# A change to a kernel

A Trainium2 kernel in Tile. Each change is traced through the code before it is run; then its result is given, and at the end why.

## The inputs

From the reference program:

~~~python
D_MODEL = 1024
BATCH = 1
SEQ = 512
DEPTH = 1
CHUNK = 64
CONV_CH = D_MODEL
CONV_WIDTH = 31
SG_WIDTH = D_MODEL
SG_HEADS = 8
SG_HEAD_DIM = SG_WIDTH // SG_HEADS
SG_BLOCK = 128
N_GROUPS = 4
EXPERTS_PER_GROUP = 8
N_EXPERTS = N_GROUPS * EXPERTS_PER_GROUP
TOP_K = 2
D_EXPERT = D_MODEL // 2
EXPERT_BLOCK = 256
IN_COLS = 2 * CONV_CH + 2 * SG_WIDTH + 2 * D_MODEL
EPS = 1e-6
DEPTH_2 = 2
N_META = 16
MIX_WIDTH = D_MODEL
ATTN_WIDTH = MIX_WIDTH // 2
CONV_WIDTH_2 = MIX_WIDTH - ATTN_WIDTH
HEAD_DIM = 64
N_Q_HEADS = ATTN_WIDTH // HEAD_DIM
N_KV_HEADS = 2
GROUP = N_Q_HEADS // N_KV_HEADS
KV_WIDTH = N_KV_HEADS * HEAD_DIM
CONV_GROUPS = 8
CONV_K = 3
WINDOW = 128
BLOCK = 128
LEAD_PAD = BLOCK - N_META
ROPE_THETA = 500000.0
ROT_DIM = HEAD_DIM // 4
D_FF = 4 * D_MODEL
IN_WIDTH = ATTN_WIDTH + 2 * KV_WIDTH + 3 * CONV_WIDTH_2
_drawn_inputs = setup_inputs
def setup_inputs(seed=0):
    out = dict(first_inputs(seed))
    for name, value in second_inputs(seed + 1).items():
        if name != "x":
            out[name + "_2"] = value
    return out
def setup_inputs(seed=0):
    import zlib
    import numpy as np
    out = dict(_drawn_inputs(seed))
    spreads = {}
    factors = {'sg_ln_g': 8.712,
     'b_sg': 18.482,
     'b_router_group': 50.854,
     'b_router_expert': 31.675,
     'sinks_2': 8.0,
     'conv_b': 3.312,
     'conv_ln_g': 5.864,
     'conv_ln_b': 6.898,
     'b_conv_out': 2.813,
     'sg_ln_b': 23.046,
     'b_sg_out': 3.339,
     'b_out': 3.79,
     'norm_ffn_g': 5.009}
    for name, (base, spread) in spreads.items():
        noise = np.random.default_rng([zlib.crc32(name.encode()), seed]).standard_normal(out[name].shape)
        drawn = base * np.exp(spread * noise) if base else spread * noise
        out[name] = __import__('jax').numpy.asarray(drawn.astype(out[name].dtype))
    for name, factor in factors.items():
        out[name] = (out[name] * factor).astype(out[name].dtype)
    return out
~~~

## The kernel

This version passes the check below. Parts that the changes do not touch are left out, as marked.

~~~python
from collections import deque
from contextlib import ExitStack
import numpy as np
import concourse.bacc as _bacc
import concourse.bass as bass
import concourse.tile as tile
from concourse import mybir
from concourse.bass import ds
from concourse.bass_utils import run_bass_kernel_spmd
F32 = mybir.dt.float32
F32R = mybir.dt.float32r
BF16 = mybir.dt.bfloat16
I32 = mybir.dt.int32
AF = mybir.ActivationFunctionType
ALU = mybir.AluOpType
AX = mybir.AxisListType
PSUM = bass.MemoryType.PSUM
D = 1024
KC = 8
T = 512
NT = 4
EPS = 1e-6
TAPS = 31
UNIT = 1024
NE = 32
NSTAT = 2
NHEAVY = 6
# ... lines 28 to 34 stand in the diff
        self.at, n = {}, 0
        for name, w in spec:
            self.at[name] = (n, w)
            n += w
        self.n = n
C1 = Cols([
    ("g_mix", 8), ("b_a1", 8), ("b_a2", 8), ("b_u", 8), ("b_ga", 8), ("b_gb", 8),
    ("conv_b", 8), ("cln_g", 8), ("cln_b", 8), ("b_co", 8), ("b_so", 8), ("b_out", 8),
    ("g_ffn", 8), ("g_fin", 8), ("g_sg", 8), ("conv_w", 8 * TAPS),
])
CS = Cols([
    ("ident", 128), ("tri", 128), ("ii", 64), ("eye32", 32), ("iota64", 64), ("iota128", 128), ("iota32", 32),
    ("g4", 4), ("e8", 8), ("sort", 32), ("cap", 32), ("off", 1), ("pid", 1), ("p64", 1),
])
C2 = Cols([("pre", 8), ("post", 8), ("mpre", 8), ("mpost", 8), ("ag", 4), ("cg", 4), ("cw", 12)])
class Stream:
    def __init__(self, nc, raw, parts, ahead):
        self.nc, self.raw, self.parts, self.ahead = nc, raw, parts, ahead
        self.todo, self.ready, self.split = deque(), deque(), 0
        self.late, self.lag = deque(), False
    def plan(self, *sources):
        self.todo.extend((s, True) for s in sources)
    def plan_raw(self, *sources):
        self.todo.extend((s, False) for s in sources)
    def _emit(self):
        nc = self.nc
        src, cut = self.todo.popleft()
        src = src() if callable(src) else src
        w = self.raw.tile([128, UNIT], F32, tag="raw", name="raw")
        nc.sync.dma_start(w, src)
        if not cut:
            self.ready.append((w, None))
            return
        hi = self.parts.tile([128, UNIT], F32R, tag="whi", name="whi")
        lo = self.parts.tile([128, UNIT], F32R, tag="wlo", name="wlo")
        nc.scalar.activation(hi, w, AF.Copy)
        self.late.append((lo, w, hi))
        if not self.lag:
            self.lower()
        self.ready.append((hi, lo))
        self.split += 1
    def lower(self):
        while self.late:
            lo, w, hi = self.late.popleft()
            self.nc.vector.tensor_tensor(lo, w, hi.bitcast(F32), op=ALU.subtract)
    def begin(self, n, parts):
        src, m = [self.todo.popleft()[0] for _ in range(n)], UNIT // parts
        w = [self.raw.tile([128, UNIT], F32, tag="raw", name="raw") for _ in range(n)]
        for _ in range(n):
            self.ready.append((self.parts.tile([128, UNIT], F32R, tag="whi", name="whi"),
                               self.parts.tile([128, UNIT], F32R, tag="wlo", name="wlo")))
            self.split += 1
        pieces = [(i, slice(j * m, j * m + m)) for j in range(parts) for i in range(n)]
        self.cuts = deque((w[i], self.ready[i], s) for i, s in pieces)
        return [lambda i=i, s=s: self.nc.sync.dma_start(w[i][:, s], src[i][:, s]) for i, s in pieces]
    def cut(self, n):
        for _ in range(n):
            w, (hi, lo), s = self.cuts.popleft()
            self.nc.scalar.activation(hi[:, s], w[:, s], AF.Copy)
            self.nc.vector.tensor_tensor(lo[:, s], w[:, s], hi[:, s].bitcast(F32), op=ALU.subtract)
    def get(self, ahead=None):
        self.prefetch(1 + (self.ahead if ahead is None else ahead))
        u = self.ready.popleft()
        if u[1] is not None:
            self.split -= 1
        return u
    def prefetch(self, n):
        while self.todo and (not self.ready or self.split < n and len(self.ready) - self.split < 6):
            self._emit()
class Kernel:
    def __init__(self, tc, a, dbg=None):
        self.tc, self.nc, self.a, self.dbg = tc, tc.nc, a, dbg or {}
        self.bg = deque()
    def run_bg(self, n):
        while n > 0 and self.bg:
            n -= self.bg.popleft()()
    def split(self, hi, lo, src):
        self.nc.scalar.activation(hi, src, AF.Copy)
        self.nc.vector.tensor_tensor(lo, src, hi.bitcast(F32), op=ALU.subtract)
    def mm3(self, out, whi, wlo, xhi, xlo, first, last):
# ... lines 115 to 177 left out
    def chunk(self, name, dt=F32):
        return self.ck.tile([128, T], dt, tag="ck", bufs=39, name=name)
    def bank(self, name, shape=(128, T)):
        return self.ps.tile(list(shape), F32, tag="bank", bufs=8, name=name)
    def block1(self, x1):
        nc, tc, a, ws = self.nc, self.tc, self.a, self.ws
        chunk, bank, col = self.chunk, self.bank, self.col
# ... lines 185 to 209 left out
        held = []
# ... lines 211 to 234 left out
        with ExitStack() as es:
            rp = es.enter_context(tc.tile_pool(name="rp1", bufs=1, side="right", reuse_waits="tile"))
            def tmp(name, dt=F32):
                return rp.tile([128, T], dt, tag="tmp", bufs=5, name=name)
            def small(name):
                return rp.tile([128, NT], F32, tag="small", bufs=4, name=name)
            act(rp.tile([128, 1], F32, name="soon"), self.eps, AF.Sqrt)
# ... lines 242 to 244 left out
            loads = [lambda c=c: nc.sync.dma_start(x1[c], a["xT"][c]) for c in range(KC)]
# ... lines 246 to 250 left out
            for c in range(KC):
                if c in (0, 4):
                    ws.cut(1)
                hi, lo = chunk("gh", F32R), chunk("gl", F32R)
                act(hi, x1[c], AF.Copy, scale=col("g_mix", c))
# ... lines 256 to 258 left out
                act(sq[c], x1[c], AF.Square)
                stt(lo, x1[c], col("g_mix", c), hi.bitcast(F32), op0=ALU.mult, op1=ALU.subtract)
# ... lines 261 to 266 left out
            rsb = chunk("rsb")
# ... lines 268 to 273 left out
            def rms_rows(diag):
# ... lines 275 to 277 left out
                act(rp.tile([128, 1], F32, name="early"), self.eps, AF.Sigmoid)
                bg.extend((1.3, lambda c=c: normed(c)) for c in range(KC))
                bg.append(first.pop())
            def normed(c):
                n, hl = tmp("xn"), (chunk("xnh", F32R), chunk("xnl", F32R))
                stt(n, x1[c], col("g_mix", c), rsb, op0=ALU.mult, op1=ALU.mult)
# ... lines 284 to 288 left out
            wst = rp.tile([128, 8, 128], F32, name="wst")
            rows = {}
            ones_r = rp.tile([2, 128], F32R, name="ones_r")
            act(ones_r, self.ones[:2], AF.Copy)
            ypad = TAPS - 1
            A, y = [None] * KC, x1
            def padded(name):
                return rp.tile([128, T + ypad], F32, tag="A", bufs=KC, name=name)
            def tap(c, i):
                s = A[c][:, i:i + T]
# ... lines 299 to 348 left out
            def cn_out(c):
                tt(y[c], y[c], state["r"], op=ALU.mult)
                act(y[c], y[c], AF.Silu, bias=col("cln_b", c), scale=col("cln_g", c))
                yn.append((chunk("yh", F32R), chunk("yl", F32R)))
# ... lines 353 to 371 left out
            for c in range(KC):
# ... lines 373 to 401 left out
                if c == 4:
                    for h in range(2):
                        def row(i, n=1):
                            return bass.AP(tensor=a["rows"].tensor, offset=a["rows"].offset + i * D + h * T, ap=[[0, n], [1, T]])
                        rows["v", h] = chunk("bv")[:2], chunk("bvh", F32R)[:2], chunk("bvl", F32R)[:2]
                        nc.gpsimd.dma_start(rows["v", h][0], row(0, 2))
                        for i in (1, 2):
                            rows[i, h] = chunk("sgr")[:2]
# ... lines 410 to 417 left out
            st = rp.tile([128, NT, 2, 6], F32, name="st")
            for h in range(2):
# ... lines 420 to 435 left out
                for t in range(NT):
                    v[t][h] = chunk("v")
# ... lines 438 to 441 left out
            mv = rp.tile([128, NT, 2], F32, name="mv")
# ... lines 443 to 457 left out
            sgb = [chunk("sgb") for _ in range(2)]
# ... lines 459 to 465 left out
            for c in range(KC):
                p = bank("p")
                products([p], xn)
                uc = chunk("u")
# ... lines 470 to 484 left out
            def head(h):
# ... lines 486 to 494 left out
                s[h] = chunk("sh", F32R), chunk("sl", F32R)
                lag(*s[h], sv)
            mixb = []
            def gate_b(c):
                p = bank("p")
                products([p], xn)
                mixb.append(chunk("gb") if c < 6 else padded("gb")[:, :T])
# ... lines 502 to 519 left out
            for c in range(KC):
                p = bank("p")
                products([p], xn)
                ga.append(chunk("ga"))
# ... lines 524 to 528 left out
            def conv_out(c, p):
                stt(ga[c], p, col("b_co", c), ga[c], op0=ALU.add, op1=ALU.mult)
                tt(mixb[c], mixb[c], ga[c], op=ALU.add)
                mix.append((chunk("mh", F32R), chunk("ml", F32R)))
# ... lines 533 to 541 left out
    def mixed(self, x1, mix, rp, rt):
        nc = self.nc
        wr = rp.tile([128, KC, 4 + NE], F32, name="wr")
        nc.sync.dma_start(wr, self.a["wr"])
        x = []
        for c in range(KC):
            x.append(self.chunk("x0"))
            nc.sync.dma_start(x[c], self.a["xT"][c])
        acc, hg = self.chunk("acc"), [None] * KC
        tok = rt.tile([128, NT, D], F32, name="tok")
        pl = [self.bank("pl") for _ in range(NT)]
        def tokens(c):
# ... lines 554 to 556 left out
            p = self.bank("pt")
# ... lines 558 to 565 left out
        for c in range(KC):
# ... lines 567 to 571 left out
            nc.vector.scalar_tensor_tensor(x1[c], p, self.col("b_out", c), x[c], op0=ALU.add, op1=ALU.add)
            hg[c] = self.chunk("hg")
            nc.vector.tensor_scalar(hg[c], x1[c], self.col("g_ffn", c), None, op0=ALU.mult)
            if c == 0:
                nc.scalar.activation(acc, x1[c], AF.Square)
            else:
                sq = self.chunk("sq")
                nc.scalar.activation(sq, x1[c], AF.Square)
                nc.vector.tensor_tensor(acc, acc, sq, op=ALU.add)
                tokens(c - 1)
            if c == KC - 2:
                nc.scalar.activation(rp.tile([128, 1], F32, name="warm"), self.eps, AF.Sqrt)
# ... lines 584 to 590 left out
    def router(self, acc, tok, pl, rp):
        nc, a = self.nc, self.a
        V, tt = nc.vector, nc.vector.tensor_tensor
        def new(name, *shape, dt=F32, pool=None):
            return (pool or rp).tile([128] + list(shape), dt, name=name)
        def keep(name, *shape, dt=F32):
            return new(name, *shape, dt=dt, pool=self.cp)
        def first(name, vals, m, iota, n):
            e = new(name + "_e", NT, n)
            tt(e, vals, m[:, :, None].to_broadcast([128, NT, n]), op=ALU.is_equal)
            io = iota[:, None, :].to_broadcast([128, NT, n])
            tt(e, e, io, op=ALU.mult)
# ... lines 603 to 605 left out
            tt(o, io, i[:, :, None].to_broadcast([128, NT, n]), op=ALU.is_equal)
# ... lines 607 to 616 left out
        for h in range(2):
            for t in range(NT):
                hh[t][h] = self.chunk("hh", F32R)
                nc.scalar.activation(hh[t][h], tok[:, t, h * 512:h * 512 + 512], AF.Copy, scale=r[:, t:t + 1])
        self.hh, self.hl = hh, hl
        def lower(h):
            for t in range(NT):
                hl[t][h] = self.chunk("hl", F32R)
# ... lines 625 to 642 left out
        A = []
# ... lines 644 to 647 left out
        A = [t.rearrange("p t g e -> p t (g e)") for t in A]
# ... lines 649 to 670 left out
        gt = [self.chunk("gt") for _ in range(2)]
# ... lines 672 to 706 left out
        def rows():
# ... lines 708 to 710 left out
            rwT = self.chunk("rwT")
# ... lines 712 to 722 left out
        def keys():
# ... lines 724 to 733 left out
            for i in range(2):
                kd.append(self.chunk("kd"))
                self.diag(kd[i], self.key[i], self.TT)
        def keys_rows(i):
            pb, kb = self.bank("pb"), self.chunk("keyb")
# ... lines 739 to 811 left out
    def setup(self, g):
        blocks, table = self.groups[g], self.rwp if g else self.rw
        nb = len(blocks)
        P = []
        for i in range(2):
            pt = self.chunk("P", F32R)[:, :2 * nb * 128].rearrange("p (t n) -> p t n", t=2)
            for b, ps in enumerate(blocks):
                n = len(ps)
                m = 128 // n
                io = self.cst("iota128", m)
                self.nc.vector.tensor_tensor(
                    pt[:, :, b * 128:b * 128 + 128].rearrange("p t (q j) -> p t q j", q=n),
                    io[:, None, None, :].to_broadcast([128, 2, n, m]),
                    table[:, 2 * i:2 * i + 2, ps[0]:ps[0] + n, None].to_broadcast([128, 2, n, m]), op=ALU.is_equal)
            P += [pt[:, 0], pt[:, 1]]
        self.xg[g] = [[self.chunk("xg", F32R) for _ in range(4)] for _ in blocks]
        self.onehot[g] = P
    def gather(self, g, *cs):
        blocks, P = self.groups[g], self.onehot[g]
        n = 128 * len(blocks)
        pg = [self.bank("pg") for _ in cs]
        for s, src in enumerate((self.hh, self.hl)):
            for p, c in zip(pg, cs):
                for t in range(NT):
                    self.nc.tensor.matmul(p[:, s * n:s * n + n], src[t][c // 4][:, (c % 4) * 128:(c % 4) * 128 + 128],
                                          P[t], start=t == 0, stop=t == NT - 1)
        for p, c in zip(pg, cs):
            for b, ps in enumerate(blocks):
                q = len(ps)
                dst = self.xg[g][b][c // 2].rearrange("p (c q s j) -> p c q s j", c=2, q=q, s=2)[:, c % 2]
                view = p[:, :2 * n].rearrange("p (s b q j) -> p b q s j", s=2, b=len(blocks), q=q)[:, b]
                self.nc.scalar.activation(dst, view, AF.Copy)
    def experts(self, x1, rp, rest):
        nc, ws = self.nc, self.ws
        V, mm = nc.vector, nc.tensor.matmul
        groups, xg, onehot = self.groups, self.xg, self.onehot
        wsl, hs, made = {}, {}, {}
        def setup_weights(g):
            table = self.rwp if g else self.rw
            pw = self.bank("pw")
            for b, ps in enumerate(groups[g]):
                m = 128 // len(ps)
                for q, p in enumerate(ps):
                    for t in range(NT):
                        mm(pw[q * m:q * m + m, b:b + 1], onehot[g][t][:, b * 128 + q * m:b * 128 + q * m + m].bitcast(F32),
                           table[:, t, NE + p:NE + p + 1], start=t == 0, stop=t == NT - 1)
            wsl[g] = rp.tile([128, 2], F32, tag="wsl", bufs=4, name="wsl")
            V.tensor_copy(wsl[g][:, :len(groups[g])], pw[:, :len(groups[g])])
        def gu(g, b, q, fill):
            pg, pu = self.bank("gate"), self.bank("up")
            light = len(groups[g][b]) == 2
            for j in range(8):
                hi, lo = ws.get()
                po = (pg, pu)[j % 2]
                for kk in range(2):
                    c = 2 * (j // 2) + kk
                    xt, s = xg[g][b][c // 2], slice(kk * 512, kk * 512 + 512)
                    if light:
                        xh = xt[:, kk * 256 + q * 128:kk * 256 + q * 128 + 128]
                    else:
                        xh, xl = xt[:, kk * 256:kk * 256 + 128], xt[:, kk * 256 + 128:kk * 256 + 256]
                    mm(po, xh, hi[:, s], start=c == 0, stop=False)
                    mm(po, xh, lo[:, s], start=False, stop=c == KC - 1 and light)
                    if not light:
                        mm(po, xl, hi[:, s], start=False, stop=c == KC - 1)
                fill(j)
            gs, us = self.chunk("gs"), self.chunk("us")
            nc.scalar.activation(gs, pg, AF.Copy)
            V.tensor_copy(us, pu)
            return gs, us
        def hidden(g, b, q, gs, us):
            light = len(groups[g][b]) == 2
            m, eye = (64, self.cst("ii")) if light else (128, self.ident)
            if light:
                t = self.bank("gT")
                pt = [t[:, :256], t[:, 256:]]
            else:
                pt = [self.bank("gT"), self.bank("uT")]
            for src, dst in zip((gs, us), pt):
                for f in range(4):
                    mm(dst[:, f * m:(f + 1) * m], src[:, f * 128:(f + 1) * 128], eye, start=True, stop=True)
# ... lines 893 to 910 stand in the diff
                if final and k == 3:
                    ws.prefetch(LATE)
                for h in range(2):
                    for q in range(n):
                        i = (h + q) % 2
                        mm(py[i][q * m:q * m + m], hs[g, b, q][:, k * m:k * m + m], w[q][:, i * 512:i * 512 + 512],
                           start=k == 0, stop=k == 3)
                slot(n)
            ys, wc = [], wsl[g][:, b:b + 1]
            for h in range(2):
                yh = rp.tile([128, T], F32R, tag="y", bufs=12, name="yh")
                yl = rp.tile([128, T], F32R, tag="y", bufs=12, name="yl")
                nc.scalar.activation(yh, py[h], AF.Copy, scale=wc)
                V.scalar_tensor_tensor(yl, py[h], wc, yh.bitcast(F32), op0=ALU.mult, op1=ALU.subtract)
                ys.append((yh, yl))
            return ys, pt
        def combine(batch, c):
            pc = self.bank("pc")
            last = len(batch) - 1
            for n, (ys, pt) in enumerate(batch):
                yh, yl = ys[c // 4]
                s = slice((c % 4) * 128, (c % 4) * 128 + 128)
                mm(pc, yh[:, s], pt, start=n == 0, stop=False)
                mm(pc, yl[:, s], pt, start=False, stop=n == last)
            V.tensor_tensor(x1[c], x1[c], pc, op=ALU.add)
        class Spread:
            def __init__(self):
                self.pieces, self.left, self.credit = deque(), 1, 0.0
            def put(self, pieces, slots, wait):
                self.pieces.extend(pieces)
                self.left, self.credit, self.wait = slots, 0.0, wait
            def slot(self, n=1):
                if self.pieces:
                    self.left -= n
                    self.wait -= n
                    if self.wait < 0:
                        self.credit += n * len(self.pieces) / max(self.left + n, 1)
                        self.run(int(self.credit + 1e-6))
            def run(self, n):
                for _ in range(min(n, len(self.pieces))):
                    self.credit -= 1
                    self.pieces.popleft()()
        gathers, combines = Spread(), Spread()
        def slot(n=1):
            gathers.slot(n)
            combines.slot(n)
        def later(batch):
            if batch:
                combines.run(99)
                combines.put([lambda c=c: combine(batch, c) for c in range(KC)], 32, 4)
        rest = deque(rest)
        batch, prev = [], None
        steps = self.steps(groups)
        n_gu = 0
        for i, (kind, g, b, q) in enumerate(steps):
            if kind == "down":
                final = i == len(steps) - 1
                if final:
                    later(batch)
                    batch = []
                    combines.run(len(combines.pieces) - 5)
# ... lines 972 to 983 stand in the diff
                if g + 1 < len(groups):
                    self.setup(g + 1)
                    ahead = sum(8 for s in steps[i:] if s[0] == "gu" and s[1] == g)
                    ahead += sum(4 * len(groups[s[1]][s[2]]) for s in steps[i:] if s[0] == "down" and s[1] < g)
                    ahead += sum(4 * len(ps) for ps in groups[g][:-1])
                    gathers.put([lambda g=g, c=c: self.gather(g + 1, c) for c in range(KC)]
                                + [lambda g=g: setup_weights(g + 1)], ahead - 1, 1)
                if n_gu == 1:
                    rest.appendleft(lambda: setup_weights(0))
            def fill(j):
                if j == 1 and prev:
                    hidden(*prev)
                if rest and (n_gu or j in (3, 5, 7)) and j > 1:
                    rest.popleft()()
                slot()
            prev = (g, b, q) + gu(g, b, q, fill)
            n_gu += 1
    def overflow(self, x1, rp):
        nc, tc = self.nc, self.tc
        V, mm = nc.vector, nc.tensor.matmul
        tt, ts, stt = V.tensor_tensor, V.tensor_scalar, V.scalar_tensor_tensor
        ctr = rp.tile([128, 1], F32, name="ctr")
        V.memset(ctr, 0.0)
        n = nc.values_load(self.ntot[0:1, 0:1], min_val=0, max_val=NE + 16)
        with tc.For_i(0, n, 1):
            def new(name, *shape, dt=F32):
                return rp.tile([128] + list(shape), dt, name=name)
            d, m, kk = new("od", NE), new("om", NE), new("ok", NE)
            ts(d, self.oov, ctr, -1.0, op0=ALU.subtract, op1=ALU.mult)
            tt(m, self.nov, d, op=ALU.is_gt)
            stt(m, d, 0.0, m, op0=ALU.is_ge, op1=ALU.mult)
            stt(kk, self.cst("iota32"), float(KEY), self.cst("cap"), op0=ALU.mult, op1=ALU.add)
            stt(kk, d, 128.0, kk, op0=ALU.mult, op1=ALU.add)
            key, ef, ei = new("okey", 1), new("oef", 1), new("oei", 1, dt=I32)
            stt(kk, kk, 1.0, m, op0=ALU.mult, op1=ALU.mult, accum_out=key)
            stt(m, m, 1.0, self.eo, op0=ALU.mult, op1=ALU.mult, accum_out=ef)
# ... lines 1020 to 1026 stand in the diff
                s = slice(t * 128, t * 128 + 128)
                k0, k1 = (self.key[i][:, t:t + 1] for i in range(2))
                w0, w1 = (self.wts[i][:, t:t + 1] for i in range(2))
                ts(P[:, s], io, k0, None, op0=ALU.is_equal)
                stt(P[:, s], io, k1, P[:, s], op0=ALU.is_equal, op1=ALU.add)
                ts(Pw[:, s], io, k0, w0, op0=ALU.is_equal, op1=ALU.mult)
                ts(Pt[:, s], io, k1, w1, op0=ALU.is_equal, op1=ALU.mult)
            tt(Pw, Pw, Pt, op=ALU.add)
            pw = self.bank("pw")
            for t in range(NT):
                mm(pw[:, 0:1], Pw[:, t * 128:t * 128 + 128], self.ones[:, 0:1], start=t == 0, stop=t == NT - 1)
            wc = new("owc", 1)
            V.tensor_copy(wc, pw[:, 0:1])
            xs = []
            for q in range(2):
                p = self.bank("pg")
                for j in range(4):
                    o = p[:, j * 128:j * 128 + 128]
                    for t in range(NT):
                        for i, src in enumerate((self.hh, self.hl)):
                            mm(o, src[t][q][:, j * 128:j * 128 + 128].bitcast(F32), P[:, t * 128:t * 128 + 128],
                               start=t + i == 0, stop=t + i == NT)
                xs.append(self.chunk("ox"))
                V.tensor_copy(xs[q], p)
            pgu = [self.bank("gate"), self.bank("up")]
            def weights(j, h):
                w = self.chunk("ow")
                nc.sync.dma_start(w, self.a["we"][ds(e, 1), j].rearrange("o p n -> (o p) n")[:, h * 512:h * 512 + 512])
                return w
            for j in range(8):
                for h in range(2):
                    c = 2 * (j // 2) + h
                    mm(pgu[j % 2], xs[c // 4][:, (c % 4) * 128:(c % 4) * 128 + 128], weights(j, h),
                       start=c == 0, stop=c == KC - 1)
            gus, pT = [], []
            for i in range(2):
                gus.append(self.chunk("ogu"))
                V.tensor_copy(gus[i], pgu[i])
                pT.append(self.bank("oT"))
                for f in range(4):
                    mm(pT[i][:, f * 128:f * 128 + 128], gus[i][:, f * 128:f * 128 + 128], self.ident, start=True, stop=True)
            hid = self.chunk("oh")
            nc.scalar.activation(hid, pT[0], AF.Silu)
            tt(hid, hid, pT[1], op=ALU.mult)
            py = [self.bank("y0"), self.bank("y1")]
            for k in range(4):
                for h in range(2):
                    mm(py[h], hid[:, k * 128:k * 128 + 128], weights(8 + k, h), start=k == 0, stop=k == 3)
            base = new("obase", 1)
            ts(base, self.cst("pid"), key, None, op0=ALU.add)
            PT = self.chunk("oPT")
            ts(PT, self.keyb[0], base, None, op0=ALU.is_equal)
            stt(PT, self.keyb[1], base, PT, op0=ALU.is_equal, op1=ALU.add)
            ys = [self.chunk("oy") for _ in range(2)]
            for h in range(2):
                ts(ys[h], py[h], wc, None, op0=ALU.mult)
            for c in range(KC):
                pc = self.bank("pc")
                mm(pc, ys[c // 4][:, (c % 4) * 128:(c % 4) * 128 + 128], PT, start=True, stop=True)
                tt(x1[c], x1[c], pc, op=ALU.add)
    NM = 16
    N2 = 528
    MID = 272
    T2 = ([(0, 16), (16, 128), (144, 128)], [(272, 128), (400, 128)])
    def chunk2(self, name, dt=F32):
        return self.c2.tile([128, self.N2], dt, tag="c2", bufs=42, name=name)
    def pair(self, name):
        return self.p2.tile([128, 2, 512], F32, tag="mm", bufs=3, name=name)
    def b2(self, name):
        return self.p2.tile([128, 512], F32, tag="b", bufs=2, name=name)
    def half(self, meta, hf):
        return slice(self.MID, self.N2) if hf else slice(0 if meta else self.NM, self.MID)
    def tiles2(self, meta, hf):
        return self.T2[hf][(0 if meta or hf else 1):]
    def cols2(self, meta):
        return slice(0 if meta else self.NM, self.N2)
    def whole(self, ps, meta):
        if meta:
            n = self.N2 // 2
            return ps[:, :, :n], lambda t: t.rearrange("p (a n) -> p a n", a=2)
# ... lines 1107 to 1181 left out
    class Chain:
        def __init__(self, k, mean, meta, cols=None):
            self.k, self.mean, self.meta, self.cols = k, mean, meta, cols
            self.acc = [k.c2.tile([128, k.MID], F32, tag="acc", bufs=4, name="acc") for _ in range(2)]
# ... lines 1186 to 1191 left out
        def add(self, hf, src):
# ... lines 1193 to 1198 left out
            sq = k.c2.tile([128, k.MID], F32, tag="sq", bufs=2, name="sq")
# ... lines 1200 to 1202 left out
        def stats(self, hf):
# ... lines 1204 to 1206 left out
            pr, r = k.b2("pr"), k.c2.tile([128, 4], F32, tag="r", bufs=6, name="r")
# ... lines 1208 to 1221 left out
        def diag(self, hf, r, tiles):
            k, nc = self.k, self.k.nc
            self.d[hf] = d = k.c2.tile([128, k.MID], F32, tag="d", bufs=2, name="d")
# ... lines 1225 to 1238 left out
        def squares(k, r, meta):
            out, o = [], 0 if meta else 1
            for n in (3 - o, 2):
                t = k.c2.tile([128, 4], F32, tag="pw", bufs=4, name="pw")
# ... lines 1243 to 1246 left out
        def powers(self):
            k, nc = self.k, self.k.nc
            out = []
            for hf in range(2):
# ... lines 1251 to 1253 left out
                t = [k.c2.tile([128, 4], F32, tag="pw", bufs=4, name="pw") for _ in range(2)]
# ... lines 1255 to 1272 left out
    def block2(self, h, out):
# ... lines 1274 to 1294 left out
        of, op = C1.at["g_fin"][0], C2.at["pre"][0]
# ... lines 1296 to 1361 left out
        for l in range(2):
# ... lines 1363 to 1404 left out
            vtok, vmeta = self.chunk2("vtok"), self.c2.tile([128, 128], F32, tag="vm", bufs=1, name="vm")
# ... lines 1406 to 1421 left out
            yA = self.c2.tile([128, 4, N2], F32, tag="yA", bufs=1, name="yA")
            class Tile:
                pass
            def scores(u, j):
                if j == 0:
                    u.S, u.pT = [[None] * 2 for _ in range(2)], {}
                    u.sm = self.c2.tile([128, 4, 4, 2], F32, tag="sm", bufs=3, name="sm")
# ... lines 1429 to 1475 left out
            def tile(t):
                u = Tile()
                u.nq, u.q0 = 128, NM + t * 128
                u.k0 = 0 if t == 0 else u.q0 - 128
                u.ncol = 144 if t == 0 else 256
                u.m0 = 256 - u.ncol
                own = vtok[:, t * 128:t * 128 + 128]
                if t == 0:
                    u.blocks = [(0, NM, vmeta), (NM, 128, own)]
                else:
                    u.blocks = [(0, 128, vtok[:, t * 128 - 128:t * 128]), (128, 128, own)]
                return u
# ... lines 1488 to 1706 left out
    on = (d < 16)[:, None]
# ... lines 1708 to 1730 left out
def pack(i):
# ... lines 1732 to 1735 left out
    cols = lambda v: v.reshape(-1, 128).T
    o = {}
    o["xT"] = np.ascontiguousarray(f("x")[0].T.reshape(KC, 128, T))
# ... lines 1739 to 1769 left out
    o["metaT"] = f("meta_tokens_2").T.reshape(KC, 128, 16)
# ... lines 1771 to 1790 left out
def body(tc, a):
    nc = tc.nc
    with ExitStack() as es:
        k = Kernel(tc, a)
        cp = es.enter_context(tc.tile_pool(name="cp", bufs=1))
        raw = es.enter_context(tc.tile_pool(name="raw", bufs=8))
        parts = es.enter_context(tc.tile_pool(name="parts", bufs=5))
# ... lines 1798 to 1808 left out
        with ExitStack() as e1:
            k.ck = e1.enter_context(tc.tile_pool(name="ck", bufs=1))
            k.ps = e1.enter_context(tc.tile_pool(name="ps", bufs=1, space=PSUM))
            mix = k.block1(x2)
            with tc.tile_pool(name="rs", bufs=1, side="right", reuse_waits="tile") as rs:
                with tc.tile_pool(name="rt", bufs=1, side="right", reuse_waits="tile") as rt:
# ... lines 1815 to 1817 left out
                with tc.tile_pool(name="rp", bufs=1, side="right", reuse_waits="tile") as rp:
                    k.experts(x2, rp, rest)
        k.c2 = es.enter_context(tc.tile_pool(name="c2", bufs=1, reuse_waits="tile"))
        k.p2 = es.enter_context(tc.tile_pool(name="p2", bufs=1, space=PSUM, reuse_waits="tile"))
        k.block2(h, a["out"])
def kernel(**inputs):
# ... lines 1824 to 1826 left out
    a["out"] = nc.dram_tensor("out_0", [KC, 128, T], F32, kind="ExternalOutput").ap()
# ... lines 1828 to 1830 left out
    return np.ascontiguousarray(r.results[0]["out_0"].reshape(D, T).T)[None]
~~~

## The check

Each version is built for the chip and then run in the instruction-level simulator with its race detector on. The run must end, and the outputs must be finite and agree with the reference within bounds. A version can fail by a data race, a semaphore race, a deadlock, NaN or inf, wrong values, a read of memory that it has not written, or a refusal by the build. The simulator fills memory that was never written with NaN and refuses most reads of bytes that still belong to an earlier tile. Tile gives a tile its slot at its first write; tiles of one tag take their slots in the order in which the code first writes them, while other ready work may be reordered; a deadlock over slots is found when the kernel is built. The race detector takes semaphore waits and drains, with what follows from them, as order. Queue order serves between TensorE's matmuls and transposes, except in the row-tile case below; on another engine it does not order a compute instruction's write after an earlier compute instruction's read, whatever the distance. It also counts as data races, when nothing orders them, two engines on one PSUM bank and 32-partition quadrant, reads included; two matmuls from different row tiles of one tiling mode into one bank and quadrant; and two Pool instructions in which different Q7 cores both read or both write the same 16 partitions, the cores being counted from each operand's start partition. A wait on an engine's compute instruction covers its earlier compute instructions. Most reads of SBUF or PSUM bytes last written under another tensor's name are refused, padding included.

## Change 1, to the kernel above

~~~diff
--- before.py
+++ after.py
@@ -28,7 +28,7 @@
 KEY = 1024
 EARLY = 3
 STEP = 0.66
-LATE = 2
+LATE = 4
 LOWER = 3
 class Cols:
     def __init__(self, spec):
@@ -893,18 +893,18 @@
             h = hs[g, b, q] = self.chunk("hs")[:, :4 * m]
             nc.scalar.activation(h, pt[0], AF.Silu)
             V.tensor_tensor(h, h, pt[1], op=ALU.mult)
-        def to_tokens(g, b):
+        def to_tokens(g, b, final):
             ps = groups[g][b]
             base = rp.tile([128, 1], F32, tag="base", bufs=2, name="base")
             V.tensor_scalar(base, self.cst("pid" if len(ps) == 1 else "p64"), float(ps[0] * KEY), None, op0=ALU.add)
-            pt = self.chunk("PT", F32R)
+            pt = rp.tile([128, T], F32R, tag="y", bufs=12, name="PT") if final else self.chunk("PT", F32R)
             V.tensor_scalar(pt, self.keyb[0], base, None, op0=ALU.is_equal)
             V.scalar_tensor_tensor(pt, self.keyb[1], base, pt.bitcast(F32), op0=ALU.is_equal, op1=ALU.add)
             return pt
         def down(g, b, final):
             n = len(groups[g][b])
             m = 128 // n
-            pt = to_tokens(g, b)
+            pt = to_tokens(g, b, final)
             py = [self.bank("y0"), self.bank("y1")]
             for k in range(4):
                 w = [ws.get(0 if final else None)[0] for _ in range(n)]
@@ -972,12 +972,14 @@
                     hidden(*prev)
                     combines.run(len(combines.pieces) - 3)
                 batch.append(down(g, b, final))
+                if final:
+                    combines.run(99)
+                    self.overflow(x1, rp)
                 if len(batch) == 2 or final:
                     later(batch)
                     batch = []
                 if final:
                     combines.run(99)
-                    self.overflow(x1, rp)
                 continue
             if n_gu == 1 or n_gu > 1 and b == q == 0:
                 gathers.run(99)
@@ -1020,7 +1022,7 @@
             V.tensor_copy(ei, ef)
             ts(ctr, ctr, 1.0, None, op0=ALU.add)
             e = nc.sync.value_load(ei[0:1, 0:1], min_val=0, max_val=NE - 1)
-            io = rp.tile([128,128], F32, tag="y", bufs=12, name="oio")
+            io = self.chunk("oio")[:, :128]
             ts(io, self.cst("iota128"), key, None, op0=ALU.add)
             P, Pw, Pt = self.chunk("oP"), self.chunk("oPw"), self.chunk("oPt")
             for t in range(NT):
~~~

### Trace

1. Hunks, in order.
- `LATE` goes from 2 to 4: the depth of `ws.prefetch(LATE)` in the final `down`; tags `raw` (8 slots), `whi` and `wlo` (5 each).
- `to_tokens` takes `final`: the final `PT` moves from tag `ck` (39 slots) to tag `y` (12 slots) of `rp`, still [128, 512] F32R.
- `down` passes `final` on.
- `combines.run(99)` and `self.overflow` now run before `later(batch)` of the final batch; `x1`, tags `y`, `ck`, `bank`.
- `io` in `overflow` moves from tag `y` to `self.chunk("oio")[:, :128]`.

2. Prefetch depth. `ws.get(0)` calls `prefetch(1)`. At `k == 3`, `prefetch(4)` emits while `self.split < 4` and fewer than 6 uncut units are ready.
- Can `whi` run out? At most 4 split units stand ready. The `down` units are taken as `ws.get(...)[0]` and given to `mm` beside the F32 `hs`, which matches uncut F32 `raw` tiles, so they hold no `whi`. Four of 5 slots suffice.
- Their readers come in `block2`, after the loop, so all four pairs are held across `For_i`. `overflow` loads through `self.chunk("ow")` and asks `parts` for nothing.
- `raw`: the `k == 3` units (n ≤ 2) are read by matmuls traced after the prefetch. Four cut units add 4 tiles, released by `activation(hi, w)` and the subtract in `lower`: 6 of 8. If `lag` defers the subtract, the 4 stay held, still within 8.
- The plan of units and the setting of `lag` are left out.

3. Tag `y` at the final step. Each `down` takes 4 tiles (`yh`, `yl`, twice), so a batch of two blocks holds 8.
- `later(batch)` at the final step first runs `combines.run(99)`, which traces the readers of every older batch, then queues at most one batch.
- That queued batch holds at most 8 tiles. The final `down` adds `PT` (1) and `ys` (4): 8 + 1 + 4 = 13 against 12 slots. Does the thirteenth write stall for ever?
- Combines of the queued batch: 8 pieces; after `run(len - 5)` c = 0..2 have run, and `run(len - 3)` runs c = 3, 4. `combine` reads `ys[c // 4]`, so c = 0..3 are the last readers of the h = 0 tiles.
- Those four tiles (two per block) have all readers traced before `down`. Live count: 4 + 1 + 4 = 9.
- The old readers need no new `y` tile, only `pc` banks and `x1`. The wait for a slot therefore ends.

4. First write of the new `PT`. `V.tensor_scalar(pt, self.keyb[0], base, ...)` writes all [128, 512] under this name before the `scalar_tensor_tensor` reads `pt.bitcast(F32)`. VectorE writes SBUF, the dtype is unchanged, and 2 KiB per partition equals the `yh` size, so the tag does not grow.

5. Order around the loop. After the final `down`, `combines.run(99)` traces the remaining pieces, which ends the older batch. `overflow` follows, then `later(batch)` queues 8 combines and the second `run(99)` traces them.
- `x1[c]` receives the same addends in another order: the overflow terms, then the final block. `overflow` reads `hh`, `hl`, `key`, `keyb`, `wts`, and touches `x1` only in `tt(x1[c], x1[c], pc, op=ALU.add)`. Only rounding moves.
- Live across the loop: `PT` and 4 `ys`, all tag `y`. With `io` moved, the body allocates nothing of tag `y`, so no trip can reuse or wait on these 5 slots.
- Banks: `py` is evacuated inside `down`, and `pc` of the final combines is first written after the loop. No `bank` tile crosses it.
- With n = 0 trips, `ys` and `PT` are already written and the combines read them directly. Trip 0, a middle trip and the last each rewrite `io` before use.

6. `io` in tag `ck`. `ts(io, self.cst("iota128"), key, ...)` writes columns 0..127, and the reads take the same view, so no unwritten column is read.
- Held from outside: `hh` 8, `hl` 8, `keyb` 2, which makes 18.
- Body: `io`, `P`, `Pw`, `Pt`, `ox` 2, `ow` 16 + 8, `ogu` 2, `oh`, `oPT`, `oy` 2 = 36 allocations, one more than before. 18 + 36 exceeds 39, so slots recycle.
- Each `ow` is freed by its one matmul. `io` dies after t = 3, before any `ow` has a reader. Peak mandatory set: 18 + `io`, `P`, `Pw`, `Pt` = 22, later 18 + `xs` 2 + one `ow`. Both are under 39.
- The final `PT` in `y` takes no `ck` slot during the loop.

7. Neighbours. No manual semaphore is added or removed; the dependencies of the prefetch copy on ScalarE and of the `x1` adds on VectorE come from tile accesses. `tokens`, `router` and `block2` are untouched.

8. Weighing. No printed line gives a certain fault. The possible one is a slot deadlock in the deeper prefetch, whose plan is not printed; the printed counts are 4 of 5 and 6 of 8. The riskiest new access is the post-loop read of `pt` and `ys` in `combine`, closed by `io = self.chunk("oio")[:, :128]`, which leaves tag `y` untouched in the loop. The version should pass.

Verdict before the run: it passes the check (chance of passing: 77 in 100).

### Result

The version passed the check.

## Why change 1 passed

A near version deadlocked:

~~~text
DeadlockException: Deadlock detected!
Tile oP_9602 (needed by I-9564, BassTileLoopBlock from kernel.py::1010) is waiting for a slot of tag 'ck' of pool 'ck' (bufs=39); only 19 of that tag's slots are held (by PT_9473, hh_3400, hh_3402, hh_3404, hh_3406, hh_3408, hh_3410, hh_3412, hh_3414, hl_3538, hl_3540, hl_3542, hl_3544, hl_3546, hl_3548, hl_3550, hl_3552, keyb_3985, keyb_4025), but this control-flow block can't start until as many are free as its body uses.
If the tiles on a line above must be live at the same time, raise bufs= for their tag or give some of them another tag.
  line 1830, in kernel: with tile.TileContext(nc) as tc:
~~~

From that version to this one:

~~~diff
--- before.py
+++ after.py
@@ -894,9 +894,9 @@
             nc.scalar.activation(h, pt[0], AF.Silu)
             V.tensor_tensor(h, h, pt[1], op=ALU.mult)
-        def to_tokens(g, b):
+        def to_tokens(g, b, final):
             ps = groups[g][b]
             base = rp.tile([128, 1], F32, tag="base", bufs=2, name="base")
             V.tensor_scalar(base, self.cst("pid" if len(ps) == 1 else "p64"), float(ps[0] * KEY), None, op0=ALU.add)
-            pt = self.chunk("PT", F32R)
+            pt = rp.tile([128, T], F32R, tag="y", bufs=12, name="PT") if final else self.chunk("PT", F32R)
             V.tensor_scalar(pt, self.keyb[0], base, None, op0=ALU.is_equal)
             V.scalar_tensor_tensor(pt, self.keyb[1], base, pt.bitcast(F32), op0=ALU.is_equal, op1=ALU.add)
@@ -905,5 +905,5 @@
             n = len(groups[g][b])
             m = 128 // n
-            pt = to_tokens(g, b)
+            pt = to_tokens(g, b, final)
             py = [self.bank("y0"), self.bank("y1")]
             for k in range(4):
@@ -1023,5 +1023,5 @@
             ts(ctr, ctr, 1.0, None, op0=ALU.add)
             e = nc.sync.value_load(ei[0:1, 0:1], min_val=0, max_val=NE - 1)
-            io = rp.tile([128,128], F32, tag="y", bufs=12, name="oio")
+            io = self.chunk("oio")[:, :128]
             ts(io, self.cst("iota128"), key, None, op0=ALU.add)
             P, Pw, Pt = self.chunk("oP"), self.chunk("oPw"), self.chunk("oPt")
~~~

The tightest place is the entry of `tc.For_i` in `overflow`. The rule comes from the message: a control-flow block cannot start until as many slots of a tag are free as its body uses, a need that likely stops at `bufs` less the outer tiles it reads.

Change 1 moves `self.overflow(x1, rp)` ahead of the final batch's combines, so the final `pt` is read after the loop and holds its slot across it.

In the near version that tile was `self.chunk("PT", F32R)`. The message lists `PT_9473`, 8 `hh`, 8 `hl` and 2 `keyb`: 19 of 39 held, 20 free, too few, so `oP_9602` waited. `PT_9473` is released only by combines that follow the loop. The build found the cycle and gave no program. In the original kernel those combines ran before `overflow`, so `PT` was already released.

The line `rp.tile([128, T], F32R, tag="y", bufs=12, name="PT") if final` returns `ck` to 18 held and 21 free, which passed. Tag `y` holds `PT` and four `ys` tiles, 5 of 12, across the loop.

The near body, with 35 `ck` tiles, needed more than 20 slots; this body, with 36 after `self.chunk("oio")`, fits in 21. The body likely claims 39 minus the 18 outer tiles it reads; the message prints no such count. `PT` in `y` with `io` left in `y`: not run.

On a chip. No chip run of this version is shown, and a pass in the simulator leaves that open.

The trace in hindsight. The outcome came partly by a wrong test. Step 6 held the deciding fact, that the final `PT` takes no `ck` slot, but closed on "Peak mandatory set ... Both are under 39". That test would also clear the near version (19 + 3 = 22). The test is free slots at loop entry: 20 deadlocked, 21 passed. Its counts 18 and 36 are right.

Step 8's "closed by `io = self.chunk("oio")[:, :128]`" is right that the loop then leaves tag `y` untouched, but it misses the fault that the message reports: the shortage is in `ck`, and the `tag="y"` choice for `PT` removes it. With `io` in `y`, 7 of 12 slots would be free for it (not run).

Step 3 says that `later(batch)` at the final step first runs `combines.run(99)`. It does so only under `if batch:`, and a non-empty batch there holds one block. The 8-tile case arises when the batch is empty and the previous batch is still queued; the bound of 9 live tiles holds either way.

Step 2 guessed that `down` units are uncut and rested on the left-out plan and `lag`; the result settles that `LATE = 4` builds and runs.

To carry over. When a change moves a `For_i` block ahead of a tile's last reader, list by tag the tiles now held across the block. For each tag that the block's body uses, compare the free slots at entry with what the passing version left free, not only the peak live set with `bufs`.
